# A change to a kernel

A Trainium2 kernel in Tile. Each change is traced through the code before it is run; then its result is given, and at the end why.

## The inputs

From the reference program:

~~~python
D_MODEL = 1024
BATCH = 1
SEQ = 256
DEPTH = 2
GRID_W = 64
CTX_LEN = 256
N_MIXERS = 2
N_A = (DEPTH + 1) // 2
N_B = DEPTH // 2
MLA_HEADS = 8
QK_NOPE = 128
QK_ROPE = 64
V_DIM = 128
QK_DIM = QK_NOPE + QK_ROPE
Q_LORA = 384
KV_LORA = 256
ROPE_THETA = 10000.0
Q_BLOCK = 128
GM_CHUNK = 128
GM_GROUPS = 8
GM_HALF = 2 * D_MODEL
GM_GROUP_DIM = GM_HALF // GM_GROUPS
FFN_HIDDEN = 4 * D_MODEL
N_MOD = 6
EPS = 1e-6
REL_BUCKETS = 32
REL_MAX_EXACT = 16
REL_MAX_DIST = 128
ATTN_HEADS = 8
GLA_HEADS = 4
GLA_DK = 64
GLA_DV = 128
GLA_RANK = 16
GLA_TAU = 16.0
GLA_CHUNK = 64
SWA_HEADS = ATTN_HEADS
SWA_KV_HEADS = 2
SWA_DH = 64
SWA_WINDOW = 128
MOBA_HEADS = ATTN_HEADS
MOBA_KV_HEADS = 2
MOBA_DH = 128
MOBA_BLOCK = 256
MOBA_TOPK = 3
MOBA_Q_CHUNK = 32
A_WIDTH = GLA_HEADS * GLA_DV
B_WIDTH = SWA_HEADS * SWA_DH
C_WIDTH = MOBA_HEADS * MOBA_DH
EVEN_WIDTH = A_WIDTH + B_WIDTH
EVEN_COLS = 2832
ODD_SPLITS = (C_WIDTH, MOBA_KV_HEADS * MOBA_DH, MOBA_KV_HEADS * MOBA_DH, C_WIDTH)
def setup_inputs(seed=0):
    out = dict(first_inputs(seed))
    for name, value in second_inputs(seed + 1).items():
        if name != "x":
            out[name + "_2"] = value
    return out
def setup_inputs(seed=0):
    import zlib
    import numpy as np
    out = dict(_drawn_inputs(seed))
    spreads = {}
    factors = {'ctx': 2.887,
     'norm_mix_g': 2.79,
     'mla_q_a_norm': 8.0,
     'mla_kv_a_norm': 8.0,
     'mla_q_norm': 8.0,
     'mla_k_norm': 8.0,
     'gm_ln_g': 4.91,
     'gm_ln_b': 8.0,
     'gm_bs': 4.926,
     'norm_gain_2': 3.822,
     'final_gain_2': 2.902,
     'rel_bias_2': 3.108,
     'gla_b_up_2': 3.451,
     'gla_norm_gain_2': 8.0,
     'swa_sinks_2': 8.0}
    for name, (base, spread) in spreads.items():
        noise = np.random.default_rng([zlib.crc32(name.encode()), seed]).standard_normal(out[name].shape)
        drawn = base * np.exp(spread * noise) if base else spread * noise
        out[name] = __import__('jax').numpy.asarray(drawn.astype(out[name].dtype))
    for name, factor in factors.items():
        out[name] = (out[name] * factor).astype(out[name].dtype)
    return out
~~~

## The kernel

This version passes the check below. Parts that the changes do not touch are left out, as marked.

~~~python
import math
from contextlib import ExitStack
import numpy as np
import concourse.bass as bass
import concourse.tile as tile
from concourse import mybir
from concourse._compat import with_exitstack
from concourse.masks import make_identity
F32 = mybir.dt.float32
F32R = mybir.dt.float32r
I32 = mybir.dt.int32
BF16 = mybir.dt.bfloat16
AF = mybir.ActivationFunctionType
ALU = mybir.AluOpType
AX = mybir.AxisListType
PSUM = bass.MemoryType.PSUM
DRAM = bass.MemoryType.DRAM
P = 128
D = 1024
S = 256
EPS = 1e-6
SLOT = 1024
# ... lines 23 to 28 stand in the diff
        self.items = []
        self.n_dma = 0
        self.n_prep = 0
# ... lines 32 to 35 left out
        self.limit = 1 << 30
# ... lines 37 to 41 left out
    def raw_item(self, ap, a, b, fn):
        self.items.append(("a", ap, a, b, fn))
# ... lines 44 to 48 left out
        t = self.raw.tile([P, SLOT], F32, name="raw", tag="raw")
# ... lines 50 to 61 left out
            hi = self.hi.tile([P, SLOT], F32R, name="whi", tag="whi")
# ... lines 63 to 72 left out
    def start(self):
        while self.n_dma < min(len(self.items), N_RAW):
            self._dma()
    def upto(self, i):
        while self.n_prep <= min(i, len(self.items) - 1):
            self._prep()
    def get(self, held=0):
        w = self.n_get
        self.n_get += 1
        i = self.order[w]
        first = self.order[w - held]
        last = min(w + AHEAD, len(self.order) - 1, w - held + N_SPLIT - 1)
        self.upto(i)
        self.upto(min(self.order[last], self.limit))
        return self.parts.pop(i)
@with_exitstack
def fused_kernel(ctx: ExitStack, tc: tile.TileContext, a, out):
    nc = tc.nc
    pe, act, dve, pool = nc.tensor, nc.scalar, nc.vector, nc.gpsimd
    const = ctx.enter_context(tc.tile_pool(name="const", bufs=1))
    keep = ctx.enter_context(tc.tile_pool(name="keep", bufs=1))
    rawp = ctx.enter_context(tc.tile_pool(name="rawp", bufs=N_RAW))
# ... lines 95 to 102 stand in the diff
        return accp.tile([P, 512], F32, name="acc", tag="acc")
    def wk():
        return wkp.tile([P, 512], F32, name="wk", tag="wk")
    def small(n, name, dt=F32):
        return sm.tile([P, n], dt, name=name, tag=name)
    def mm(o, l, r, start, stop_):
        pe.matmul(o, l, r, start=start, stop=stop_)
    def mm3(o, l, r, start, stop_):
        mm(o, l[0], r[0], start, False)
        mm(o, l[0], r[1], False, False)
        mm(o, l[1], r[0], False, stop_)
    def split(src, hi, lo):
        act.activation(out=hi, in_=src, func=AF.Copy)
        dve.tensor_tensor(out=lo, in0=src, in1=hi.bitcast(F32), op=ALU.subtract)
    def stt(o, i0, sc, i1, op0, op1, **kw):
        dve.scalar_tensor_tensor(out=o, in0=i0, scalar=sc, in1=i1, op0=op0, op1=op1, **kw)
    def tt(o, i0, i1, op):
        dve.tensor_tensor(out=o, in0=i0, in1=i1, op=op)
    def ts(o, i, s1, s2, op0, op1):
        dve.tensor_scalar(out=o, in0=i, scalar1=s1, scalar2=s2, op0=op0, op1=op1)
    def ts1(o, i, s1, op0):
# ... lines 124 to 158 stand in the diff
            ("mla_kv_a_norm", 2), ("gm_ln_g", 16), ("mla_q_norm", 1), ("mla_k_norm", 1)]]
    col = {}
    with tc.tile_pool(name="vecp", bufs=1) as vecp:
        for i, group in enumerate(VEC):
# ... lines 163 to 165 left out
            for nm, cnt in group:
                src = a[nm]
                if nm in ("mla_q_norm", "mla_k_norm"):
                    src = src[:, 0:P]
                elif len(src.shape) == 2:
                    src = src.rearrange("l (k p) -> (l k) p", p=P)
                else:
                    src = src.rearrange("(k p) -> k p", p=P)
# ... lines 174 to 180 left out
            for nm, cnt in group:
                col[nm] = c[:, r:r + cnt]
                r += cnt
    ada_b = [col["ada_b"][:, i * 48:(i + 1) * 48] for i in range(2)]
    gmix = [col["norm_mix_g"][:, i * 8:(i + 1) * 8] for i in range(2)]
    gffn = [col["norm_ffn_g"][:, i * 8:(i + 1) * 8] for i in range(2)]
    g2 = [col["norm_gain_2"][:, i * 8:(i + 1) * 8] for i in range(2)]
    qag, kvag = col["mla_q_a_norm"], col["mla_kv_a_norm"]
    st = Stream(nc, rawp, hip, lop)
# ... lines 190 to 242 stand in the diff
                st.upto(st.n_prep)
# ... lines 244 to 253 stand in the diff
        n, done = len(weights), 0
        for i, w in enumerate(weights):
            while done < len(e) and done * n <= i * len(e):
                st.items.append(e[done])
                done += 1
            st.weight(*w)
        for x in e[done:]:
# ... lines 261 to 278 stand in the diff
    add(w_ + grid(a["gm_w_in"][0], D, 0, 2048), [(1, 2), (1, 3)])
    add(grid(a["gm_w_out"][0], 2048, 0, D), [(1, 4)])
    add(grid(a["ffn_w1"][1], D, 0, 4096), [(1, 5)])
    add(grid(a["ffn_w2"][1], 4096, 0, D))
    we, wd = a["w_in_even_2"][0], a["w_in_odd_2"][0]
    EV_NAT = [(512, 352), (864, 352), (1216, 336)]
    add([(cols(we, k, 2, c0, cn), 2, cn) for c0, cn in EV_NAT for k in range(0, 8, 2)])
    add(grid(we, D, 256, 512) + grid(we, D, 2064, 2320) + grid(we, D, 2320, 2832) + grid(we, D, 0, 256)
        + grid(we, D, 1552, 2064))
# ... lines 288 to 290 left out
    def finish_tile(k, ps, g, nstat):
        xk = xT[:, k, :]
        if g is not None:
            stt(xk, ps, g[:, k:k + 1], xk, ALU.mult, ALU.add)
        else:
            tt(xk, xk, ps, ALU.add)
        sq = sm.tile([P, S], F32, name="sqx", tag="sqx")
        act.activation(out=sq, in_=xk, func=AF.Square)
        mm(nstat[:, 0:S], ones, sq, k == 0, k == 7)
    def new_stat():
        return stp.tile([P, 512], F32, name="stat", tag="stat")
    def out_proj(kt, rhs, finish):
        for j in range(4):
            y = [acc(), acc()]
            for b in range(kt // 4):
                w = st.get()
                for i in range(2):
                    c = slice(i * P, (i + 1) * P)
                    for k in range(4):
                        kk = b * 4 + k
                        mm3(y[i][:, 0:S], (w[0][:, k, c], w[1][:, k, c]), rhs(kk), kk == 0, kk == kt - 1)
            for i in range(2):
                finish(2 * j + i, y[i][:, 0:S])
    def modulated(stat, scale, shift, hT):
        rb = sm.tile([P, S], F32, name="rstd", tag="rstd", bufs=1)
        rsqrt(rb, stat[:, 0:S], S, 1.0 / D)
        for k in range(8):
            t = sm.tile([P, S], F32, name="modt", tag="modt")
            hi, lo = hT[0][:, k, :], hT[1][:, k, :]
            stt(t, xT[:, k, :], scale[:, k:k + 1], rb, ALU.mult, ALU.mult)
            act.activation(out=hi, in_=t, func=AF.Identity, bias=shift[:, k:k + 1])
            stt(lo, t, shift[:, k:k + 1], hi.bitcast(F32), ALU.add, ALU.subtract)
    def transposed_pair(rhs):
        ws = [st.get(), st.get(1)]
        o = wk()
        for i in range(2):
            c = slice(i * P, (i + 1) * P)
            for k in range(8):
                w = ws[k // 4]
# ... lines 330 to 359 stand in the diff
            ropek = [m0.tile([P, 2, 64], F32, name=f"ropek{i}") for i in range(2)]
            pool.dma_start(out=cosn, in_=a["cos"].rearrange("(t p) d -> p t d", p=P))
# ... lines 362 to 389 stand in the diff
                    sv = sinn[:, t, :].rearrange("p (g h e) -> p g h e", g=2, h=2)
                    gv = g.rearrange("p (g h e) -> p g h e", g=2, h=2)
# ... lines 392 to 439 stand in the diff
                for t in range(2):
                    for k in range(2):
                        kk = k2 * 2 + k
                        tok = slice(t * P, (t + 1) * P)
                        mm3(qa[t][:, 0:384], (hx[0][:, kk, tok], hx[1][:, kk, tok]),
                            (w[0][:, k, :], w[1][:, k, :]), kk == 0, kk == 7)
            for k in range(2):
# ... lines 447 to 578 stand in the diff
            h, t = units[u]
            o = wk()
            for j in range(4):
                pe.transpose(o[:, j * P:(j + 1) * P], e[:, j * P:(j + 1) * P], ident)
            if t == 0:
                PT[h] = m2p.tile([P, 4, S], F32, name="pT", tag="pT")
# ... lines 585 to 615 stand in the diff
                a_scores(u + 2)
            a_trans(u)
            if u % 2 == 0 and u > 0:
                a_out(u // 2 - 1)
# ... lines 620 to 626 stand in the diff
    def ffn(i, stat):
        hT = new_hT()
        ada_need(i, 3, 4)
        modulated(stat, mod[i, 4], mod[i, 3], hT)
        with ExitStack() as es:
            fp = es.enter_context(tc.tile_pool(name=f"ffn{i}", bufs=2))
            f1 = es.enter_context(tc.tile_pool(name=f"ffnh{i}", bufs=1))
            hid = [f1.tile([P, 32, S], F32R, name=f"hid{j}") for j in range(2)]
            for g in range(16):
# ... lines 636 to 638 left out
                hh = hid[0][:, 2 * g:2 * g + 2].rearrange("p h t -> p (h t)")
# ... lines 640 to 648 left out
    stat = ffn(0, stat)
# ... lines 650 to 652 left out
    with ExitStack() as es:
        gp = es.enter_context(tc.tile_pool(name="gp", bufs=2))
# ... lines 655 to 723 left out
        stat = new_stat()
        out_proj(16, lambda k: (ug[0][:, k], ug[1][:, k]), lambda k, ps: finish_tile(k, ps, mod[1, 2], stat))
    NB = 384
# ... lines 727 to 729 left out
    with tc.tile_pool(name="brp", bufs=1) as brp:
        rel = brp.tile([33, 8], F32, name="rel")
        tab = brp.tile([33, 2 * NB], F32, name="tab")
# ... lines 733 to 744 left out
        for c0, off in ((0, NB), (P, P), (2 * P, 0)):
# ... lines 746 to 752 left out
    stat = ffn(1, stat)
# ... lines 754 to 762 left out
    def head_softmax(o, h, own_first, scale, pool_, sink=None):
# ... lines 764 to 767 left out
        nm = small(2, "nm2")
# ... lines 769 to 787 left out
        for j, src in enumerate((2, 1, 0) if own_first else (2, 0, 1)):
            pe.transpose(o[:, j * P:(j + 1) * P], s[:, src * P:(src + 1) * P], ident)
        pt = pool_.tile([P, NB], F32, name="hpt", tag="hpt", bufs=3)
# ... lines 791 to 798 left out
            t = sm.tile([P, S], F32, name="modt", tag="modt")
# ... lines 800 to 803 left out
        rb = pool_.tile([P, S], F32, name="rb")
# ... lines 805 to 813 left out
    with ExitStack() as es:
        ep = es.enter_context(tc.tile_pool(name="ep", bufs=1))
        e2 = es.enter_context(tc.tile_pool(name="e2", bufs=2))
# ... lines 817 to 832 left out
        rb, rc, rs = row_factors(stat, ep, 0.125)
# ... lines 834 to 856 left out
        kn = ep.tile([P, 2, 256], F32, name="knat")
# ... lines 858 to 862 left out
        for i in range(2):
# ... lines 864 to 866 left out
            act.activation(out=g, in_=g, func=AF.Silu)
        adT = ep.tile([32, S], F32, name="adT")
        pool.memset(adT, 1.0)
        o = wk()
        for t in range(2):
            pe.transpose(o[0:16, t * P:(t + 1) * P], adn[:, t, :], ident)
        act.activation(out=adT[0:16, :], in_=o[0:16, 0:S], func=AF.Copy)
        z = wk()
        for t in range(2):
# ... lines 876 to 882 stand in the diff
        stt(laf, z, 0.0, z2, ALU.min, ALU.subtract)
        bT = wk()
        for dt_ in range(2):
            for t in range(2):
                mm(bT[:, dt_ * S + t * P:dt_ * S + (t + 1) * P], la[:, t, dt_ * P:(dt_ + 1) * P], U, True, True)
        dif = wk()
        for t in range(2):
            mm(dif[:, t * 256:(t + 1) * 256], V, la[:, t, :], True, True)
        eb = ep.tile([P, 2, S], F32, name="eb")
# ... lines 892 to 899 stand in the diff
        tt(ebr, eb, rb2, ALU.mult)
        tt(kdf, kdf, kn.rearrange("p t d -> p (t d)"), ALU.mult)
        kT = wk()
        for dt_ in range(2):
            for t in range(2):
# ... lines 905 to 911 stand in the diff
        bkT = ep.tile([P, 2, S], F32, name="bkT")
        for t in range(2):
            kv2 = kbv[:, t, 0:128].rearrange("p (g d) -> p g d", g=2)
            for i in range(2):
                pool.tensor_copy(out=kdup[:, t, :, i * 64:(i + 1) * 64], in_=kv2)
        o = wk()
        for g in range(2):
            for t in range(2):
                pe.transpose(o[:, g * S + t * P:g * S + (t + 1) * P], kdup[:, t, g, :], ident)
# ... lines 921 to 996 left out
        sc = {0: swa_s(0), 1: swa_s(1)}
# ... lines 998 to 1013 left out
                tmp = sm.tile([P, S], F32, name="modt", tag="modt")
                tt(tmp, ops[:, 0:S], bgT[:, h // 2, :], ALU.mult)
                split(tmp, cT[0][:, 4 + h // 2], cT[1][:, 4 + h // 2])
        stat = new_stat()
        out_proj(8, lambda k: (cT[0][:, k], cT[1][:, k]), lambda k, ps: finish_tile(k, ps, None, stat))
    with ExitStack() as es:
        op_ = es.enter_context(tc.tile_pool(name="op", bufs=1))
        o2 = es.enter_context(tc.tile_pool(name="o2", bufs=2))
        hT = gained(g2[1])
        rb, rc, rs = row_factors(stat, op_, 128.0 ** -0.5)
# ... lines 1024 to 1048 left out
        sc = {0: mo_s(0), 1: mo_s(1)}
# ... lines 1050 to 1059 left out
            tmp = sm.tile([P, S], F32, name="modt", tag="modt")
# ... lines 1061 to 1069 left out
            xg = sm.tile([P, S], F32, name="modt", tag="modt")
# ... lines 1071 to 1073 left out
                    xn[t][k // 4] = wk() if k else stp.tile([P, 512], F32, name="stat", tag="stat") if t else wk()
# ... lines 1075 to 1094 left out
    inv = (10000.0 ** (-np.arange(0, 32, 2, dtype=f) / f(32))).astype(f)
# ... lines 1096 to 1102 left out
    tab = np.zeros((33, 768), f)
# ... lines 1104 to 1107 left out
    same = s // 64 == t // 64
# ... lines 1109 to 1132 left out
~~~

## The check

Each version is built for the chip and then run in the instruction-level simulator with its race detector on. The run must end, and the outputs must be finite and agree with the reference within bounds. A version can fail by a data race, a semaphore race, a deadlock, NaN or inf, wrong values, a read of memory that it has not written, or a refusal by the build. The simulator fills memory that was never written with NaN and refuses most reads of bytes that still belong to an earlier tile. Tile gives a tile its slot at its first write; tiles of one tag take their slots in the order in which the code first writes them, while other ready work may be reordered; a deadlock over slots is found when the kernel is built.

## Change 1, to the kernel above

~~~diff
--- before.py
+++ after.py
@@ -23,6 +23,8 @@
 N_RAW = 5
 N_SPLIT = 6
 AHEAD = 3
+RS_MAGIC = -551520641.0
+RS_A, RS_B, RS_C, RS_M = -2.668206250168118, 3.2009214969751634, -6.9879606582847655, 0.14064561923549743
 class Stream:
     def __init__(self, nc, raw, hi, lo):
         self.nc, self.raw, self.hi, self.lo = nc, raw, hi, lo
@@ -95,8 +97,8 @@
     hip = ctx.enter_context(tc.tile_pool(name="hip", bufs=N_SPLIT))
     lop = ctx.enter_context(tc.tile_pool(name="lop", bufs=N_SPLIT))
     sm = ctx.enter_context(tc.tile_pool(name="sm", bufs=2))
-    accp = ctx.enter_context(tc.tile_pool(name="accp", bufs=4, space=PSUM))
-    wkp = ctx.enter_context(tc.tile_pool(name="wkp", bufs=3, space=PSUM))
+    accp = ctx.enter_context(tc.tile_pool(name="accp", bufs=3, space=PSUM))
+    wkp = ctx.enter_context(tc.tile_pool(name="wkp", bufs=4, space=PSUM))
     stp = ctx.enter_context(tc.tile_pool(name="stp", bufs=1, space=PSUM))
     dram = ctx.enter_context(tc.tile_pool(name="dram", bufs=1, space=DRAM))
     def acc():
@@ -124,35 +126,40 @@
         dve.tensor_scalar(out=o, in0=i, scalar1=s1, scalar2=None, op0=op0)
     def rsqrt(o, ss, n, inv, mul=1.0, pool_=None):
         pool_ = pool_ or sm
-        v = pool_.tile([P, n], F32, name="rv", tag=f"rv{n > 8}")
-        t = pool_.tile([P, n], F32, name="rt", tag=f"rt{n > 8}")
-        y = pool_.tile([P, n], I32, name="ry", tag=f"ry{n > 8}")
-        ts(v, ss, inv, EPS, ALU.mult, ALU.add)
-        ts(y, v.bitcast(I32), -0.5, 1597463007.0, ALU.mult, ALU.add)
+        v = pool_.tile([P, n], F32, name="rv", tag=f"rv{n > 16}")
+        t = pool_.tile([P, n], F32, name="rt", tag=f"rt{n > 16}")
+        y = pool_.tile([P, n], I32, name="ry", tag=f"ry{n > 16}")
+        sc = 1.0 / (RS_M * mul) ** 2
+        ts(v, ss, inv * sc, EPS * sc, ALU.mult, ALU.add)
+        ts(y, v.bitcast(I32), -0.5, RS_MAGIC, ALU.mult, ALU.add)
         yf = y.bitcast(F32)
-        z = 1.0
-        for _ in range(3):
+        def w():
             if n == 1:
                 stt(t, yf, v, yf, ALU.mult, ALU.mult)
             else:
                 tt(t, yf, yf, ALU.mult)
                 tt(t, t, v, ALU.mult)
-            stt(yf, t, -3.0 * z * z, yf, ALU.add, ALU.mult)
-            z = -2.0 * z * z * z
-        ts1(o, yf, mul / z, ALU.mult)
+        w()
+        stt(t, t, RS_A, t, ALU.add, ALU.mult)
+        stt(yf, t, RS_B, yf, ALU.add, ALU.mult)
+        w()
+        stt(o, t, RS_C, yf, ALU.add, ALU.mult)
     def square_sum(src, dst):
         j = sm.tile([P, D], BF16, name="junk", tag="junk", bufs=1)
         n = src.shape[-1]
         act.activation(out=j[:, :n], in_=src, func=AF.Square, accum_out=dst)
-    cc = const.tile([P, 8, 2], F32, name="cc")
+    cc = const.tile([P, 8, 32], F32, name="cc")
+    pool.memset(cc, 0.0)
     craw = const.tile([P, 2, 8], F32, name="craw")
     nc.sync.dma_start(out=craw[:, 0, :], in_=a["c"].rearrange("o (p j) -> p (o j)", j=8))
     nc.sync.dma_start(out=craw[:, 1, :], in_=a["c_ctx"].rearrange("(p j) -> p j", j=8))
-    act.activation(out=cc.rearrange("p j s -> p s j"), in_=craw, func=AF.Silu)
+    act.activation(out=cc[:, :, 0:2].rearrange("p j s -> p s j"), in_=craw, func=AF.Silu)
     ident = const.tile([P, P], F32, name="ident")
     make_identity(nc, ident)
     ones = const.tile([P, P], F32, name="ones")
     pool.memset(ones, 1.0)
+    sel = const.tile([P, 2], F32, name="sel")
+    dve.tensor_reduce(out=sel, in_=ident.rearrange("p (q r) -> p r q", q=4)[:, 0:2, :], axis=AX.X, op=ALU.add)
     xT = keep.tile([P, 8, S], F32, name="xT")
     VEC = [[("ada_b", 96)],
            [("norm_mix_g", 16), ("norm_ffn_g", 16), ("norm_gain_2", 16), ("final_gain_2", 8), ("mla_q_a_norm", 3),
@@ -190,53 +197,38 @@
     def cols(w, k0, kn, c0, cn):
         return w[k0 * P:(k0 + kn) * P, c0:c0 + cn].rearrange("(k p) n -> p k n", p=P)
     adw = [a["ada_w"][i].rearrange("(p j) n -> p j n", j=8) for i in range(2)]
-    ada_ps = {}
-    def first_ada(chunk, k):
-        def fn(v):
-            if chunk == 0:
-                ada_ps[k] = wk()
-            o = ada_ps[k]
-            for j in range(8):
-                mm(o[0:2, chunk * P:(chunk + 1) * P], cc[:, j, :], v[:, j, :], j == 0, j == 7)
-        return fn
     ada_acc = {}
     ada_pending = []
-    mod, half_done = {}, set()
-    def ada_mac(i, chunk, half, j2):
+    mod = {}
+    def ada_mac(i, chunk, j):
         def fn(v):
-            if j2 == 0:
+            if j == 0:
                 if len(ada_pending) > 1:
                     ada_drain(1)
-                t = keep.tile([P, 512], F32, name="adaacc", tag="adaacc", bufs=2)
-                ada_acc[i, chunk, half] = t
+                t = keep.tile([P, D], F32, name="adaacc", tag="adaacc", bufs=2)
+                ada_acc[i, chunk] = t
                 ts1(t, v[:, 0, :], cc[:, 0, 0:1], ALU.mult)
             else:
-                t = ada_acc[i, chunk, half]
-                stt(t, v[:, 0, :], cc[:, j2, 0:1], t, ALU.mult, ALU.add)
-            stt(t, v[:, 1, :], cc[:, j2 + 1, 0:1], t, ALU.mult, ALU.add)
-            if j2 == 6:
-                ada_pending.append((i, chunk, half))
+                t = ada_acc[i, chunk]
+                stt(t, v[:, 0, :], cc[:, j, 0:1], t, ALU.mult, ALU.add)
+            if j == 7:
+                ada_pending.append((i, chunk))
         return fn
     def ada_drain(n=99):
         while ada_pending and n > 0:
             n -= 1
-            i, chunk, half = ada_pending.pop(0)
-            t = ada_acc.pop((i, chunk, half))
-            o = wk()
-            for k in range(4):
+            i, chunk = ada_pending.pop(0)
+            t = ada_acc.pop((i, chunk))
+            o = wk()
+            for k in range(8):
                 mm(o[:, k:k + 1], t[:, k * P:(k + 1) * P], ones[:, 0:1], True, True)
-            if half == 0:
-                mod[i, chunk] = const.tile([P, 8], F32, name=f"mod{i}_{chunk}")
-                half_done.add((i, chunk))
-            else:
-                half_done.discard((i, chunk))
-            ks = slice(half * 4, half * 4 + 4)
-            c = mod[i, chunk][:, ks]
-            tt(c, o[:, 0:4], ada_b[i][:, chunk * 8 + half * 4:chunk * 8 + half * 4 + 4], ALU.add)
+            c = const.tile([P, 8], F32, name=f"mod{i}_{chunk}")
+            mod[i, chunk] = c
+            tt(c, o[:, 0:8], ada_b[i][:, chunk * 8:chunk * 8 + 8], ALU.add)
             if chunk in (1, 4):
-                stt(c, c, 1.0, (gmix[i] if chunk == 1 else gffn[i])[:, ks], ALU.add, ALU.mult)
+                stt(c, c, 1.0, gmix[i] if chunk == 1 else gffn[i], ALU.add, ALU.mult)
     def ada_need(i, *chunks):
-        while any((i, c) not in mod or (i, c) in half_done for c in chunks):
+        while any((i, c) not in mod for c in chunks):
             if ada_pending:
                 ada_drain(1)
             else:
@@ -244,10 +236,8 @@
     def ada_items(lst):
         r = []
         for i, chunk in lst:
-            for half in range(2):
-                c0 = chunk * D + half * 512
-                for j in range(0, 8, 2):
-                    r.append(("a", adw[i][:, j:j + 2, c0:c0 + 512], 2, 512, ada_mac(i, chunk, half, j)))
+            for j in range(8):
+                r.append(("a", adw[i][:, j:j + 1, chunk * D:(chunk + 1) * D], 1, D, ada_mac(i, chunk, j)))
         return r
     def add(weights, extra=()):
         e = ada_items(extra)
@@ -261,18 +251,14 @@
             st.items.append(x)
     def grid(w, rows, c0, c1, kt=4, cn=256):
         return [(cols(w, k, kt, c, cn), kt, cn) for c in range(c0, c1, cn) for k in range(0, rows // P, kt)]
-    for k in range(8):
-        for chunk in (0, 1):
-            st.raw_item(adw[0][:, :, chunk * D + k * P:chunk * D + (k + 1) * P], 8, P, first_ada(chunk, k))
-        if k == 0:
-            add([(cols(a["mla_wkv_a"][0], k2, 2, 0, 320), 2, 320) for k2 in range(0, 8, 2)])
+    add([(cols(a["mla_wkv_a"][0], k2, 2, 0, 320), 2, 320) for k2 in range(0, 8, 2)])
     add([(cols(a["mla_wq_a"][0], k2, 2, 0, 384), 2, 384) for k2 in range(0, 8, 2)])
-    w_ = []
-    for p in range(4):
-        w_ += [(cols(a["mla_wq_b"][0], 0, 2, p * 384, 384), 2, 384), (cols(a["mla_wq_b"][0], 2, 1, p * 384, 384), 1, 384),
-               (cols(a["mla_wkv_b"][0], 0, 2, p * 512, 512), 2, 512)]
-    add(w_, [(0, 2), (0, 3), (0, 4)])
-    add(grid(a["mla_wo"][0], D, 0, D))
+    wq = [[(cols(a["mla_wq_b"][0], 0, 2, p * 384, 384), 2, 384), (cols(a["mla_wq_b"][0], 2, 1, p * 384, 384), 1, 384)]
+          for p in range(4)]
+    wkv = [[(cols(a["mla_wkv_b"][0], 0, 2, p * 512, 512), 2, 512)] for p in range(4)]
+    add(wkv[0] + wq[0])
+    add(wq[1] + wq[2] + wq[3] + wkv[1] + wkv[2] + wkv[3], [(0, 2), (0, 3)])
+    add(grid(a["mla_wo"][0], D, 0, D), [(0, 4)])
     add(grid(a["ffn_w1"][0], D, 0, 4096), [(0, 5), (1, 0)])
     add(grid(a["ffn_w2"][0], 4096, 0, D), [(1, 1)])
     w_ = [(cols(a["gm_w_in"][0], k, 2, 2048 + n * 512, 512), 2, 512) for n in range(4) for k in range(0, 8, 2)]
@@ -330,30 +316,42 @@
                 mm3(o[:, i * S:(i + 1) * S], (w[0][:, k % 4, c], w[1][:, k % 4, c]), (rhs[0][:, k], rhs[1][:, k]),
                     k == 0, k == 7)
         return o
-    st.start()
     with ExitStack() as es:
         m1 = es.enter_context(tc.tile_pool(name="m1", bufs=1))
         cqT = [m1.tile([P, 3, S], F32R, name=f"cqT{i}") for i in range(2)]
         ckT = [m1.tile([P, 2, 512], F32R, name=f"ckT{i}") for i in range(2)]
         kpe = m1.tile([P, 4, 64], F32, name="kpe")
         sspe = m1.tile([P, 4], F32, name="sspe")
+        rk = m1.tile([P, 4], F32, name="rk")
+        rq = m1.tile([P, 2], F32, name="rq")
+        rq2 = m1.tile([P, 2], F32, name="rq2")
         ropeq = [m1.tile([P, 2, 64], F32, name=f"ropeq{i}") for i in range(2)]
         qk1 = m1.tile([P, 1], F32, name="qk1")
         tt(qk1, col["mla_q_norm"], col["mla_k_norm"], ALU.mult)
-        def rope(dst, src, tab, t, heads):
-            b = lambda ap: ap.unsqueeze(1).to_broadcast([P, heads, 16])
-            tmp = sm.tile([P, heads, 64], F32, name=f"rtmp{heads}", tag="rtmp", bufs=1)
-            for g in range(2):
-                for h in range(2):
-                    o0, s0 = g * 32 + h * 16, g * 32 + (1 - h) * 16
-                    tt(tmp[:, :, o0:o0 + 16], src[:, :, s0:s0 + 16], b(tab[1][:, t, o0:o0 + 16]), ALU.mult)
-            tt(dst, src, tab[0][:, t, :].unsqueeze(1).to_broadcast([P, heads, 64]), ALU.mult)
-            tt(dst, dst, tmp, ALU.add)
+        def rope(dst, src, tab, t, heads, rot):
+            b = lambda ap, n: ap.unsqueeze(1).to_broadcast([P, heads] + n)
+            g = lambda ap: ap.rearrange("p h (g f e) -> p h g f e", g=2, f=2)
+            tg = tab[1][:, t, :].rearrange("p (g f e) -> p g f e", g=2, f=2)
+            for f in range(2):
+                tt(g(rot)[:, :, :, f], g(src)[:, :, :, 1 - f], b(tg[:, :, f], [2, 16]), ALU.mult)
+            tt(dst, src, b(tab[0][:, t, :], [64]), ALU.mult)
+            tt(dst, dst, rot, ALU.add)
+        def gained_split(o, g, hi, lo):
+            act.activation(out=hi, in_=o, func=AF.Copy, scale=g)
+            stt(lo, o, g, hi.bitcast(F32), ALU.mult, ALU.subtract)
         with ExitStack() as e0:
             m0 = e0.enter_context(tc.tile_pool(name="m0", bufs=1))
             xc = m0.tile([P, 4, D], F32, name="xc")
-            nc.scalar.dma_start(out=xc[:, 0:2], in_=a["x"][0].rearrange("(t p) d -> p t d", p=P))
-            nc.scalar.dma_start(out=xc[:, 2:4], in_=a["ctx"][0].rearrange("(t p) d -> p t d", p=P))
+            for t4 in range(4):
+                nc.scalar.dma_start(out=xc[:, t4], in_=a["x" if t4 < 2 else "ctx"][0, t4 % 2 * P:(t4 % 2 + 1) * P, :])
+            adr = {}
+            def ada_dma(k):
+                adr[k] = m0.tile([P, 8, 2, P], F32, name="adr", tag="adr", bufs=3)
+                for chunk in range(2):
+                    nc.sync.dma_start(out=adr[k][:, :, chunk], in_=adw[0][:, :, chunk * D + k * P:chunk * D + (k + 1) * P])
+            for k in range(3):
+                ada_dma(k)
+            st.start()
             cosn = m0.tile([P, 2, 64], F32, name="cosn")
             sinn = m0.tile([P, 2, 64], F32, name="sinn")
             gpe = m0.tile([P, 2, 64], F32, name="gpe")
@@ -362,28 +360,57 @@
             pool.dma_start(out=sinn, in_=a["sin"].rearrange("(t p) d -> p t d", p=P))
             for i, nm in enumerate(("mla_q_norm", "mla_k_norm")):
                 pool.dma_start(out=gpe[:, i, :], in_=a[nm][0:1, 128:192].to_broadcast([P, 64]))
-            nT = m0.tile([P, 8, 512], F32, name="nT")
+            nx = m0.tile([P, 4, D], F32, name="nx")
             hx = [m0.tile([P, 8, S], F32R, name=f"hx{i}") for i in range(2)]
             rr = m0.tile([P, 4], F32, name="rr")
             ss4 = m0.tile([P, 4], F32, name="ss4")
-            for hf in range(2):
-                for t in range(2):
-                    square_sum(xc[:, hf * 2 + t, :], ss4[:, hf * 2 + t:hf * 2 + t + 1])
-                rsqrt(rr[:, hf * 2:hf * 2 + 2], ss4[:, hf * 2:hf * 2 + 2], 2, 1.0 / D)
-            def to_T(src, dst, t4):
-                for k4 in range(2):
-                    o = wk()
-                    for k in range(4):
-                        kk = k4 * 4 + k
-                        pe.transpose(o[:, k * P:(k + 1) * P], src[:, kk * P:(kk + 1) * P], ident)
-                    act.activation(out=dst[:, k4 * 4:k4 * 4 + 4, t4 * P:(t4 + 1) * P],
-                                   in_=o.rearrange("p (k t) -> p k t", k=4), func=AF.Copy)
             for t4 in range(4):
-                if t4 < 2:
-                    to_T(xc[:, t4], xT, t4)
-                ts1(xc[:, t4], xc[:, t4], rr[:, t4:t4 + 1], ALU.mult)
-                to_T(xc[:, t4], nT, t4)
-            for dst, gi in ((ropeq, 0), (ropek, 1)):
+                c = slice(t4, t4 + 1)
+                square_sum(xc[:, t4, :], ss4[:, c])
+                rsqrt(rr[:, c], ss4[:, c], 1, 1.0 / D)
+                ts1(nx[:, t4], xc[:, t4], rr[:, c], ALU.mult)
+            kva = [acc(), acc(), acc(), stp.tile([P, 512], F32, name="stat", tag="stat")]
+            wkv = None
+            for k in range(8):
+                w = adr.pop(k)
+                o = wk()
+                for j in range(8):
+                    q = slice(j % 4 * 32, j % 4 * 32 + 32)
+                    mm(o[q, 0:S], cc[:, j, :], w[:, j].rearrange("p c n -> p (c n)"), j < 4, j >= 4)
+                if k + 3 < 8:
+                    ada_dma(k + 3)
+                m2 = m0.tile([P, S], F32, name="m2", tag="m2", bufs=2)
+                act.activation(out=m2, in_=o[:, 0:S], func=AF.Copy)
+                o = wk()
+                for chunk in range(2):
+                    mm(o[:, chunk * 2:chunk * 2 + 2], m2[:, chunk * P:(chunk + 1) * P], sel, True, True)
+                mc = m0.tile([P, 4], F32, name="mc", tag="mc", bufs=2)
+                ts1(mc[:, 0:2], o[:, 0:2], ada_b[0][:, k:k + 1], ALU.add)
+                ts(mc[:, 2:4], o[:, 2:4], ada_b[0][:, 8 + k:9 + k], 1.0, ALU.add, ALU.add)
+                ts1(mc[:, 2:4], mc[:, 2:4], gmix[0][:, k:k + 1], ALU.mult)
+                o = wk()
+                for t4 in range(4):
+                    pe.transpose(o[:, t4 * P:(t4 + 1) * P], nx[:, t4, k * P:(k + 1) * P], ident)
+                hc = [m0.tile([P, S], F32R, name=f"hc{i}", tag=f"hc{i}", bufs=2) for i in range(2)]
+                for s_, (hi, lo) in enumerate(((hx[0][:, k, :], hx[1][:, k, :]), hc)):
+                    t = sm.tile([P, S], F32, name="modt", tag="modt")
+                    ts(t, o[:, s_ * S:(s_ + 1) * S], mc[:, 2 + s_:3 + s_], mc[:, s_:s_ + 1], ALU.mult, ALU.add)
+                    split(t, hi, lo)
+                if k % 2 == 0:
+                    wkv = st.get()
+                for t4 in range(4):
+                    tok = slice(t4 % 2 * P, (t4 % 2 + 1) * P)
+                    hk = [hx[i][:, k, tok] if t4 < 2 else hc[i][:, tok] for i in range(2)]
+                    mm3(kva[t4][:, 0:320], hk, (wkv[0][:, k % 2, :], wkv[1][:, k % 2, :]), k == 0, k == 7)
+            ssk = m0.tile([P, 4], F32, name="ssk")
+            ckn = m0.tile([P, 4, 256], F32, name="ckn")
+            rot = m0.tile([P, 1, 64], F32, name="rot")
+            for t4 in range(4):
+                dve.tensor_copy(out=ckn[:, t4, :], in_=kva[t4][:, 0:256])
+                square_sum(kva[t4][:, 0:256], ssk[:, t4:t4 + 1])
+                square_sum(kva[t4][:, 256:320], sspe[:, t4:t4 + 1])
+            rsqrt(rk, ssk, 4, 1.0 / 256)
+            for dst, gi in ((ropek, 1), (ropeq, 0)):
                 g = gpe[:, gi, :]
                 tt(dst[0], cosn, g.unsqueeze(1).to_broadcast([P, 2, 64]), ALU.mult)
                 for t in range(2):
@@ -392,48 +419,12 @@
                     dv = dst[1][:, t, :].rearrange("p (g h e) -> p g h e", g=2, h=2)
                     stt(dv[:, :, 0, :], sv[:, :, 0, :], -1.0, gv[:, :, 1, :], ALU.mult, ALU.mult)
                     tt(dv[:, :, 1, :], sv[:, :, 1, :], gv[:, :, 0, :], ALU.mult)
-            kva = [acc() for _ in range(4)]
-            wkv = None
-            for k in range(8):
-                st.limit = 2 * k + 1 + (4 if k > 0 else 0)
-                st.upto(st.limit)
-                m2 = m0.tile([2, S], F32, name="m2", tag="m2", bufs=2)
-                act.activation(out=m2, in_=ada_ps.pop(k)[0:2, 0:S], func=AF.Copy)
-                o = wk()
-                for chunk in range(2):
-                    pe.transpose(o[:, chunk * 2:chunk * 2 + 2], m2[:, chunk * P:(chunk + 1) * P], ident[0:2, 0:2])
-                mc = m0.tile([P, 4], F32, name="mc", tag="mc", bufs=2)
-                ts1(mc[:, 0:2], o[:, 0:2], ada_b[0][:, k:k + 1], ALU.add)
-                ts(mc[:, 2:4], o[:, 2:4], ada_b[0][:, 8 + k:9 + k], 1.0, ALU.add, ALU.add)
-                ts1(mc[:, 2:4], mc[:, 2:4], gmix[0][:, k:k + 1], ALU.mult)
-                hc = [m0.tile([P, S], F32R, name=f"hc{i}", tag=f"hc{i}", bufs=2) for i in range(2)]
-                for s_, (hi, lo) in enumerate(((hx[0][:, k, :], hx[1][:, k, :]), hc)):
-                    t = sm.tile([P, S], F32, name="modt", tag="modt")
-                    ts(t, nT[:, k, s_ * S:(s_ + 1) * S], mc[:, 2 + s_:3 + s_], mc[:, s_:s_ + 1], ALU.mult, ALU.add)
-                    split(t, hi, lo)
-                if k % 2 == 0:
-                    wkv = st.get()
-                for t4 in range(4):
-                    tok = slice(t4 % 2 * P, (t4 % 2 + 1) * P)
-                    hk = [hx[i][:, k, tok] if t4 < 2 else hc[i][:, tok] for i in range(2)]
-                    mm3(kva[t4][:, 0:320], hk, (wkv[0][:, k % 2, :], wkv[1][:, k % 2, :]), k == 0, k == 7)
-            st.limit = 1 << 30
-            ssk = m0.tile([P, 4], F32, name="ssk")
-            rk = m0.tile([P, 4], F32, name="rk")
-            ckn = m0.tile([P, 4, 256], F32, name="ckn")
-            kraw = m0.tile([P, 2, 64], F32, name="kraw")
             for t4 in range(4):
-                square_sum(kva[t4][:, 0:256], ssk[:, t4:t4 + 1])
-                square_sum(kva[t4][:, 256:320], sspe[:, t4:t4 + 1])
-            rsqrt(rk, ssk, 4, 1.0 / 256)
-            for t4 in range(4):
-                act.activation(out=ckn[:, t4, :], in_=kva[t4][:, 0:256], func=AF.Copy, scale=rk[:, t4:t4 + 1])
+                src = kva[t4][:, 256:320]
                 if t4 < 2:
-                    act.activation(out=kraw[:, t4, :], in_=kva[t4][:, 256:320], func=AF.Copy)
+                    rope(kpe[:, t4:t4 + 1, :], src.unsqueeze(1), ropek, t4, 1, rot)
                 else:
-                    tt(kpe[:, t4, :], kva[t4][:, 256:320], gpe[:, 1, :], ALU.mult)
-            for t in range(2):
-                rope(kpe[:, t:t + 1, :], kraw[:, t:t + 1, :], ropek, t, 1)
+                    tt(kpe[:, t4, :], src, gpe[:, 1, :], ALU.mult)
             qa = [wk(), wk()]
             for k2 in range(4):
                 w = st.get()
@@ -447,132 +438,126 @@
                 o = acc()
                 for t4 in range(4):
                     pe.transpose(o[:, t4 * P:(t4 + 1) * P], ckn[:, t4, k * P:(k + 1) * P], ident)
-                tmp = m0.tile([P, 512], F32, name="tmp4", tag="tmp4", bufs=2)
-                ts1(tmp, o, kvag[:, k:k + 1], ALU.mult)
-                split(tmp, ckT[0][:, k, :], ckT[1][:, k, :])
+                gained_split(o, kvag[:, k:k + 1], ckT[0][:, k, :], ckT[1][:, k, :])
             ssq = m0.tile([P, 2], F32, name="ssq")
-            rq = m0.tile([P, 2], F32, name="rq")
             cqn = m0.tile([P, 2, 384], F32, name="cqn")
             for t in range(2):
+                act.activation(out=cqn[:, t, :], in_=qa[t][:, 0:384], func=AF.Copy)
                 square_sum(qa[t][:, 0:384], ssq[:, t:t + 1])
             rsqrt(rq, ssq, 2, 1.0 / 384)
-            for t in range(2):
-                act.activation(out=cqn[:, t, :], in_=qa[t][:, 0:384], func=AF.Copy, scale=rq[:, t:t + 1])
+            tt(rq2, rq, rq, ALU.mult)
             for k in range(3):
-                o = acc()
+                o = wk()
                 for t in range(2):
                     pe.transpose(o[:, t * P:(t + 1) * P], cqn[:, t, k * P:(k + 1) * P], ident)
-                tmp = m0.tile([P, 512], F32, name="tmp4", tag="tmp4", bufs=2)
-                ts1(tmp[:, 0:S], o[:, 0:S], qag[:, k:k + 1], ALU.mult)
-                split(tmp[:, 0:S], cqT[0][:, k, :], cqT[1][:, k, :])
+                gained_split(o[:, 0:S], qag[:, k:k + 1], cqT[0][:, k, :], cqT[1][:, k, :])
+            for t in range(2):
+                for k4 in range(2):
+                    o = wk()
+                    for k in range(4):
+                        kk = k4 * 4 + k
+                        pe.transpose(o[:, k * P:(k + 1) * P], xc[:, t, kk * P:(kk + 1) * P], ident)
+                    act.activation(out=xT[:, k4 * 4:k4 * 4 + 4, t * P:(t + 1) * P],
+                                   in_=o.rearrange("p (k t) -> p k t", k=4), func=AF.Copy)
         m2p = es.enter_context(tc.tile_pool(name="m2p", bufs=2))
         m3p = es.enter_context(tc.tile_pool(name="m3p", bufs=1))
-        oT = [m3p.tile([P, 8, S], F32R, name=f"oT{i}") for i in range(2)]
-        pair = {}
-        def pair_tiles(p):
-            d = {}
-            for i in range(2):
-                d["qn", i] = m2p.tile([P, 2, S], F32R, name=f"qn{i}", tag=f"qn{i}")
-                d["qp", i] = m2p.tile([P, S], F32R, name=f"qp{i}", tag=f"qp{i}")
-                d["kn", i] = m2p.tile([P, 2, 512], F32R, name=f"kn{i}", tag=f"kn{i}")
-                d["kp", i] = m2p.tile([P, 512], F32R, name=f"kp{i}", tag=f"kp{i}")
-            d["v"] = m2p.tile([P, 4, 2, P], F32, name="v", tag="v")
-            pair[p] = d
+        qn = [m3p.tile([P, 8, S], F32R, name=f"qn{i}") for i in range(2)]
+        qp = [m3p.tile([P, 4, S], F32R, name=f"qp{i}") for i in range(2)]
+        rqh = m3p.tile([P, 4, 2, 2], F32, name="rqh")
+        kv = {}
         def proj_q(p):
-            d = pair[p]
             wa, wb = st.get(), st.get(1)
-            ps = [acc(), acc()]
+            q = m2p.tile([P, 2, 2, 192], F32, name="q", tag="q")
+            ss = small(4, "ssqh")
             for t in range(2):
+                ps = acc()
                 tok = slice(t * P, (t + 1) * P)
                 for k in range(3):
                     w = (wa[0][:, k], wa[1][:, k]) if k < 2 else (wb[0][:, 0], wb[1][:, 0])
-                    mm3(ps[t][:, 0:384], (cqT[0][:, k, tok], cqT[1][:, k, tok]), w, k == 0, k == 2)
-            ss = small(4, "ssqh")
-            r = small(4, "rqh")
+                    mm3(ps[:, 0:384], (cqT[0][:, k, tok], cqT[1][:, k, tok]), w, k == 0, k == 2)
+                act.activation(out=q[:, t].rearrange("p h d -> p (h d)"), in_=ps[:, 0:384], func=AF.Copy)
+                for h in range(2):
+                    square_sum(ps[:, h * 192:(h + 1) * 192], ss[:, t * 2 + h:t * 2 + h + 1])
+            qr = m2p.tile([P, 2, 2, 64], F32, name="qr", tag="qr", bufs=1)
+            rot = m2p.tile([P, 2, 64], F32, name="rotq", tag="rotq", bufs=1)
             for t in range(2):
+                rope(qr[:, t], q[:, t, :, 128:192], ropeq, t, 2, rot)
+            o = wk()
+            for h in range(2):
+                for t in range(2):
+                    pe.transpose(o[:, (h * 2 + t) * P:(h * 2 + t + 1) * P], q[:, t, h, 0:128], ident)
+            gained_split(o, qk1, *[qn[i][:, 2 * p:2 * p + 2].rearrange("p h t -> p (h t)") for i in range(2)])
+            o = wk()
+            for t in range(2):
+                pe.transpose(o[:, t * P:(t + 1) * P], qr[:, t].rearrange("p h e -> p (h e)"), ident)
+            split(o[:, 0:S], qp[0][:, p], qp[1][:, p])
+            ssv = ss.rearrange("p (t h) -> p t h", t=2)
+            r = rqh[:, p]
+            tt(ssv, ssv, rq2.unsqueeze(2).to_broadcast([P, 2, 2]), ALU.mult)
+            rsqrt(r.rearrange("p t h -> p (t h)"), ss, 4, 1.0 / 192, mul=192.0 ** -0.5)
+            tt(r, r, rq.unsqueeze(2).to_broadcast([P, 2, 2]), ALU.mult)
+        def proj_kv(p):
+            w = st.get()
+            n = m2p.tile([P, 4, 2, 2, P], F32, name="kvn", tag="kvn")
+            ss = small(8, "ssk8")
+            r = small(8, "rk8")
+            for t4 in range(4):
+                ps = acc()
+                tok = slice(t4 * P, (t4 + 1) * P)
+                for k in range(2):
+                    mm3(ps, (ckT[0][:, k, tok], ckT[1][:, k, tok]), (w[0][:, k], w[1][:, k]), k == 0, k == 1)
+                act.activation(out=n[:, t4].rearrange("p h s d -> p (h s d)"), in_=ps, func=AF.Copy,
+                               scale=rk[:, t4:t4 + 1])
                 for h in range(2):
-                    square_sum(ps[t][:, h * 192:(h + 1) * 192], ss[:, t * 2 + h:t * 2 + h + 1])
-            rsqrt(r, ss, 4, 1.0 / 192, mul=192.0 ** -0.5)
-            qs = []
-            for t in range(2):
-                q = m2p.tile([P, 2, 192], F32, name=f"q{t}", tag=f"q{t}", bufs=1)
-                tt(q, ps[t][:, 0:384].rearrange("p (h d) -> p h d", h=2),
-                   r[:, t * 2:t * 2 + 2].unsqueeze(2).to_broadcast([P, 2, 192]), ALU.mult)
-                qr = m2p.tile([P, 2, 64], F32, name=f"qr{t}", tag=f"qr{t}", bufs=1)
-                rope(qr, q[:, :, 128:192], ropeq, t, 2)
-                qs.append((q, qr))
-            d["q"] = qs
-        def proj_kv(p, half):
-            d = pair[p]
-            if half == 0:
-                d["w"] = st.get()
-            w = d["w"]
-            ps = [acc(), acc()]
+                    square_sum(n[:, t4, h, 0], ss[:, t4 * 2 + h:t4 * 2 + h + 1])
+            s3 = ss.rearrange("p (t h) -> p t h", t=4)
+            tt(s3, s3, sspe.unsqueeze(2).to_broadcast([P, 4, 2]), ALU.add)
+            rsqrt(r, ss, 8, 1.0 / 192)
+            r3 = r.rearrange("p (t h) -> p t h", t=4).unsqueeze(3)
+            kr = m2p.tile([P, 4, 2, 64], F32, name="kr", tag="kr")
+            for t4 in range(4):
+                for h in range(2):
+                    act.activation(out=n[:, t4, h, 0], in_=n[:, t4, h, 0], func=AF.Copy,
+                                   scale=r[:, t4 * 2 + h:t4 * 2 + h + 1])
+            tt(kr, kpe.unsqueeze(2).to_broadcast([P, 4, 2, 64]), r3.to_broadcast([P, 4, 2, 64]), ALU.mult)
+            kv[p] = {"n": n, "kr": kr}
+        def trans_k(p):
+            d = kv[p]
             for i in range(2):
-                tok = slice((half * 2 + i) * P, (half * 2 + i + 1) * P)
-                for k in range(2):
-                    mm3(ps[i], (ckT[0][:, k, tok], ckT[1][:, k, tok]), (w[0][:, k], w[1][:, k]), k == 0, k == 1)
-            ss = small(4, "ssk4")
-            r = small(4, "rk4")
-            for i in range(2):
-                for h in range(2):
-                    square_sum(ps[i][:, h * 256:h * 256 + 128], ss[:, i * 2 + h:i * 2 + h + 1])
-            for i in range(2):
-                ts1(ss[:, i * 2:i * 2 + 2], ss[:, i * 2:i * 2 + 2], sspe[:, half * 2 + i:half * 2 + i + 1], ALU.add)
-            rsqrt(r, ss, 4, 1.0 / 192)
-            for i in range(2):
-                t4 = half * 2 + i
-                v = ps[i].rearrange("p (h e) -> p h e", h=2)
-                rb = r[:, i * 2:i * 2 + 2].unsqueeze(2)
-                k = m2p.tile([P, 2, 128], F32, name=f"k{t4}", tag=f"k{t4}", bufs=1)
-                tt(k, v[:, :, 0:128], rb.to_broadcast([P, 2, 128]), ALU.mult)
-                kr = m2p.tile([P, 2, 64], F32, name=f"kr{t4}", tag=f"kr{t4}", bufs=1)
-                tt(kr, kpe[:, t4, :].unsqueeze(1).to_broadcast([P, 2, 64]), rb.to_broadcast([P, 2, 64]), ALU.mult)
-                act.activation(out=d["v"][:, t4], in_=v[:, :, 128:256], func=AF.Copy)
-                d["k", t4] = (k, kr)
-        def proj_T(p):
-            d = pair[p]
+                d["kn", i] = m2p.tile([P, 2, 512], F32R, name=f"kn{i}", tag=f"kn{i}")
+                d["kp", i] = m2p.tile([P, 512], F32R, name=f"kp{i}", tag=f"kp{i}")
             for h in range(2):
                 o = wk()
                 for t4 in range(4):
-                    pe.transpose(o[:, t4 * P:(t4 + 1) * P], d["k", t4][0][:, h, :], ident)
+                    pe.transpose(o[:, t4 * P:(t4 + 1) * P], d["n"][:, t4, h, 0], ident)
                 split(o, d["kn", 0][:, h, :], d["kn", 1][:, h, :])
             o = wk()
             for t4 in range(4):
-                pe.transpose(o[:, t4 * P:(t4 + 1) * P], d["k", t4][1].rearrange("p h e -> p (h e)"), ident)
+                pe.transpose(o[:, t4 * P:(t4 + 1) * P], d["kr"][:, t4].rearrange("p h e -> p (h e)"), ident)
             split(o, d["kp", 0], d["kp", 1])
-            o = wk()
-            for h in range(2):
-                for t in range(2):
-                    pe.transpose(o[:, (h * 2 + t) * P:(h * 2 + t + 1) * P], d["q"][t][0][:, h, 0:128], ident)
-            tmp = m2p.tile([P, 512], F32, name="tmp4", tag="tmp4", bufs=1)
-            ts1(tmp, o, qk1, ALU.mult)
-            split(tmp, d["qn", 0].rearrange("p h t -> p (h t)"), d["qn", 1].rearrange("p h t -> p (h t)"))
-            o = wk()
-            for t in range(2):
-                pe.transpose(o[:, t * P:(t + 1) * P], d["q"][t][1].rearrange("p h e -> p (h e)"), ident)
-            split(o[:, 0:S], d["qp", 0], d["qp", 1])
         units = [(h, t) for h in range(8) for t in range(2)]
         S_ps, P_sb, PT = {}, {}, {}
         def a_scores(u):
             h, t = units[u]
-            d, hh = pair[h // 2], h % 2
-            o = acc()
+            d, hh = kv[h // 2], h % 2
+            o = wk()
             tok = slice(t * P, (t + 1) * P)
             r = slice(hh * 64, hh * 64 + 64)
-            mm3(o, (d["qn", 0][:, hh, tok], d["qn", 1][:, hh, tok]), (d["kn", 0][:, hh], d["kn", 1][:, hh]),
-                True, False)
-            mm3(o, (d["qp", 0][r, tok], d["qp", 1][r, tok]), (d["kp", 0][r], d["kp", 1][r]), False, True)
+            mm3(o, (qn[0][:, h, tok], qn[1][:, h, tok]), (d["kn", 0][:, hh], d["kn", 1][:, hh]), True, False)
+            mm3(o, (qp[0][r, h // 2, tok], qp[1][r, h // 2, tok]), (d["kp", 0][r], d["kp", 1][r]), False, True)
             S_ps[u] = o
         def a_softmax(u):
             o = S_ps.pop(u)
+            h, t = units[u]
             nm = small(1, "nm")
+            r = rqh[:, h // 2, t, h % 2:h % 2 + 1]
             dve.tensor_reduce(out=nm, in_=o, axis=AX.X, op=ALU.max, negate=True)
+            tt(nm, nm, r, ALU.mult)
             e = m2p.tile([P, 512], F32, name="pr", tag="pr", bufs=3)
             s = small(1, "psum_")
-            act.activation(out=e, in_=o, func=AF.Exp, bias=nm, accum_out=s)
+            act.activation(out=e, in_=o, func=AF.Exp, bias=nm, scale=r, accum_out=s)
             dve.reciprocal(out=s, in_=s)
-            ts1(e, e, s, ALU.mult)
+            act.activation(out=e, in_=e, func=AF.Copy, scale=s)
             P_sb[u] = e
         def a_trans(u):
             e = P_sb.pop(u)
@@ -585,31 +570,27 @@
             tok = slice(t * P, (t + 1) * P)
             act.activation(out=PT[h][:, :, tok], in_=o.rearrange("p (k q) -> p k q", k=4), func=AF.Copy)
         def a_out(h):
-            d, hh = pair[h // 2], h % 2
+            d, hh = kv[h // 2], h % 2
             pt = PT.pop(h)
             o = acc()
             for j in range(4):
-                mm(o[:, 0:S], d["v"][:, j, hh], pt[:, j], j == 0, j == 3)
-            split(o[:, 0:S], oT[0][:, h], oT[1][:, h])
-        pair_tiles(0)
+                mm(o[:, 0:S], d["n"][:, j, hh, 1], pt[:, j], j == 0, j == 3)
+            split(o[:, 0:S], qn[0][:, h], qn[1][:, h])
+        proj_kv(0)
         proj_q(0)
-        proj_kv(0, 0)
-        proj_kv(0, 1)
-        proj_T(0)
+        trans_k(0)
         a_scores(0)
+        a_scores(1)
         a_softmax(0)
-        a_scores(1)
+        for p in range(1, 4):
+            proj_q(p)
         for u in range(16):
             p, i = u // 4, u % 4
             if p + 1 < 4:
                 if i == 0:
-                    pair_tiles(p + 1)
-                    proj_q(p + 1)
-                elif i == 1:
-                    proj_kv(p + 1, 0)
-                    proj_kv(p + 1, 1)
+                    proj_kv(p + 1)
                 elif i == 2:
-                    proj_T(p + 1)
+                    trans_k(p + 1)
             if u + 1 < 16:
                 a_softmax(u + 1)
             if u + 2 < 16:
@@ -620,7 +601,7 @@
         a_out(7)
         ada_need(0, 2)
         stat = new_stat()
-        out_proj(8, lambda k: (oT[0][:, k], oT[1][:, k]), lambda k, ps: finish_tile(k, ps, mod[0, 2], stat))
+        out_proj(8, lambda k: (qn[0][:, k], qn[1][:, k]), lambda k, ps: finish_tile(k, ps, mod[0, 2], stat))
     late = ctx.enter_context(tc.tile_pool(name="late", bufs=1))
     def new_hT():
         return [late.tile([P, 8, S], F32R, name=f"hT{i}", tag=f"hT{i}") for i in range(2)]
@@ -876,7 +857,9 @@
             mm(z[:, t * 256:(t + 1) * 256], adT[0:17, t * P:(t + 1) * P], wup, True, True)
         la = ep.tile([P, 2, 256], F32, name="la")
         laf = la.rearrange("p t d -> p (t d)")
-        z2 = ep.tile([P, 512], F32, name="z2")
+        kd = ep.tile([P, 2, 256], F32, name="kd")
+        kdf = kd.rearrange("p t d -> p (t d)")
+        z2 = kdf
         act.activation(out=z2, in_=z, func=AF.Abs)
         act.activation(out=z2, in_=z2, func=AF.Exp, scale=-1.0)
         act.activation(out=z2, in_=z2, func=AF.Ln, bias=1.0)
@@ -892,8 +875,6 @@
         ebf = eb.rearrange("p k t -> p (k t)")
         ebr = ep.tile([P, 2, S], F32, name="ebr")
         enb = ep.tile([P, 512], F32, name="enb")
-        kd = ep.tile([P, 2, 256], F32, name="kd")
-        kdf = kd.rearrange("p t d -> p (t d)")
         act.activation(out=ebf, in_=bT, func=AF.Exp)
         act.activation(out=enb, in_=bT, func=AF.Exp, scale=-1.0)
         act.activation(out=kdf, in_=dif, func=AF.Exp)
@@ -905,7 +886,7 @@
                 pe.transpose(kT[:, dt_ * S + t * P:dt_ * S + (t + 1) * P], kn[:, t, dt_ * P:(dt_ + 1) * P], ident)
         ke = ep.tile([P, 2, S], F32, name="ke")
         tt(ke.rearrange("p k t -> p (k t)"), kT, enb, ALU.mult)
-        qe = ep.tile([P, 2, S], F32, name="qe")
+        qe = ebr
         o = transposed_pair(hT)
         stt(qe.rearrange("p k t -> p (k t)"), o, 0.125, ebr.rearrange("p k t -> p (k t)"), ALU.mult, ALU.mult)
         kdup = ep.tile([P, 2, 2, P], F32, name="kdup")
~~~

### Trace

1. Hunks in order.
- Constants RS_*; `accp` 4→3 and `wkp` 3→4 banks; `stp` stays 1, total 8.
- `rsqrt`: new iteration, tag threshold n>16.
- `cc` becomes [P,8,32], zeroed; new `sel` [P,2].
- `first_ada` removed; `ada_mac` works on [P,1024] `adaacc`.
- Stream order changes; `st.start()` moves.
- `rope` takes `rot`; new `gained_split`.
- m0: `adr` (bufs 3), `nx`; `kva` is three `acc` plus `stat`; column-tiled ada matmuls; `rk`, `rq` applied later; `xT` written later.
- Attention: `qn`, `qp`, `rqh`, `kvn`, `kr`; scores move to `wk`; `oT` replaced by `qn`.
- GLA: `z2` aliases `kd`, `qe` aliases `ebr`.

2. Does `rsqrt` converge? Modulo 2^32, RS_MAGIC is 4294967296−551520641 = 3743446655; minus 2^31 that is 1595963007 = 1597463007−1500000. The result −0.5·bits+MAGIC is about −1.1e9, inside int32, so yf is minus a seed scaled by about 2^(−0.179) = 0.88. With w = y²v ≈ 0.78, t = w(w−2.668) = −1.4728, plus 3.2009 gives 1.728, times −0.883 gives −1.526. At w = 0.73: 1.786·0.854 = 1.526, so the map is flat. Second pass: w = 2.329 = 6.988/3, the stationary point; (2.329−6.988)(−1.526) = 7.110 = 1/0.140646. So o = v^(−1/2)/RS_M, and v = x/(RS_M·mul)² gives mul·x^(−1/2). The sign is positive and EPS is scaled along.

3. First ada, k=0. `mm(o[q, 0:S], cc[:, j, :], ..., j < 4, j >= 4)`: j=0..3 start quadrants 0..3 and j=4..7 add to them. The Trainium skill, PSUM — Partial Sum Buffer, states that a first matmul clears the bank only on the quadrants it writes, and that groups in different quadrants are independent. Output starts 0/32/64/96 are legal column tiles. All 128 partitions are written; columns 2..31 of `cc` are zero by `pool.memset(cc, 0.0)`. `sel[p,r]` sums `ident[p, 32q+r]`, so it is 1 where p%32 = r. `m2ᵀ·sel` sums the four quadrants: column 0 for c, column 1 for c_ctx, the layout `mc` already used. `ada_dma(k + 3)` follows the matmuls that free slot k%3; k=4 loads 7, the last.

4. PSUM slots in m0. `kva` holds 3 `acc` and 1 `stat` until `rope` and the `kpe` multiply read them. The next `acc()` is the `ckn` transpose, written after those reads. `qa` holds two `wk`; the `cqn` transposes use the two others, and `qa` is read earlier in code. No cycle forms.

5. Two engines on one bank: `dve.tensor_copy(out=ckn..., in_=kva[t4]...)` and `square_sum(kva[t4]...)`. Both touch one tile, and Tile serialises same-bank pairs of two engines within a tensor. In `gained_split`, `stt` reads `hi`, which orders it after the activation. `stt` has one PSUM tensor input, `o`; `rope` with a PSUM `src` has one per instruction too.

6. Is the deferred scaling right? `ckn` is now raw; `proj_kv` applies `scale=rk[:, t4:t4+1]` per token partition to both k and v, before `square_sum(n[:, t4, h, 0])`. Layout (h s d) is 2·2·128 = 512, matching the old `h*256` and `128:256` slices. `sspe` is added, unchanged. For q: `ss·rq2` is the sum of squares of the normalised q, and `r·rq` is the whole per-token factor, positive, so max commutes: bias −max·r, `scale=r`. `rqh[:, h//2, t, h%2]` matches `rqh[:, p]` as (t,h). `qn` is written in (h t tok) order, as `o` holds it. `rope`: `rot[g,f] = src[g,1−f]·tab1[g,f]`, the old o0/s0 pairing. Views have partition plus three free dimensions after fixing f; `kr` likewise.

7. `wk` slots in attention, 4 banks. After the prologue S1 is held (read by `a_softmax(1)` at u=0). `proj_q(1..3)` each take two short-lived `wk` tiles, freed by their own splits, with three slots available. `ada_drain` inside `st.get` takes one briefly. At u=2, S3 is held while `trans_k(1)` takes three tiles in turn; then S4 and `a_trans`. At u=14 no new scores arise. At most two scores plus one transient are live, so a slot always frees.

8. SBUF tags with bufs 2. `kvn`: kv(1) is written at u=0, beside kv0. `proj_kv(2)` at u=4 needs kv0's slot, whose last reader is `a_out(1)`, coded later in the same trip u=4. Does that cycle? The activation into `n` waits for `a_out(1)`, which needs `PT[1]` (finished at u=3) and an `acc`. `proj_kv(2)` takes `ps = acc()` four times before `a_out(1)` takes its own. Tiles of tag `acc` are first written in code order. With 3 slots, ps0, ps1 and ps2 fill them; each is released only by `act.activation(out=n[:, t4]..., in_=ps)`, which needs a `kvn` slot.

9. Which `kvn` slots exist at that point? kv0's `n` is read at `mm(o[:, 0:S], d["n"][:, j, hh, 1], ...)` in `a_out(0)` at u=2 and `a_out(1)` at u=4 (`u % 2 == 0 and u > 0`, argument u//2−1 = 1, pair 0). kv1's `n` is read until `a_out(3)` at u=8. `tag="kvn"` has no `bufs` override, so the pool's 2 apply. Both are held. The chain: the `acc` of `a_out(1)` comes after ps3 of `proj_kv(2)`; ps3 waits for a free `acc`; ps0..ps2 are freed only by writing the third `n`; that needs kv0's slot; that needs `a_out(1)`. The cycle closes on every schedule.

10. Why the old order escaped: `d["v"]` was first written at i==1 (u=5), after `a_out(1)` at u=4. The change moves that write to i==0 and ahead of the read, with four `acc` tiles against three slots. The printed loop tail `a_scores(u + 2)`, `a_trans(u)`, `a_out(u // 2 - 1)` confirms `a_out` comes last in the trip.

11. Remaining places. `kn`/`kp` of pair 2 are written at u=6; pair 0's last scores, unit 3, were coded at u=1. `a_out(h)` overwrites `qn[:, h]` at u=2h+2, after scores 2h+1 coded at u=2h−1. Stream order: 4 wkv_a, 4 wq_a, wkv0, wq0, wq1..3, wkv1..3, equal to the `get` order. `ada_mac` j=0 multiplies, j=1..7 add, with a 1×1024 item fitting SLOT; the eight one-column matmuls write disjoint columns and accumulate nothing. `xT` is written from unmodified `xc` before `finish_tile`. `z2` is last read by `stt(laf, z, 0.0, z2, ...)` before `kdf` is rewritten. Other readers of `ebr` and the body of `Stream` are left out. SBUF totals cannot be formed from the printed lines.

12. Weighing. The numerics, operands and aliases close. The one fault shown is the slot cycle between `kvn` and `acc` at u=4 (and again at u=8), certain because both tags allocate in code order. It is found at build time, before any simulated access. The forecast is a deadlock.

Verdict before the run: it deadlocks (chance of passing: 6 in 100).

### Result

The version deadlocked.

~~~text
DeadlockException: Deadlock detected!
Tile kvn_1586 (needed by I-1596, InstActivation from kernel.py::509) is waiting for a slot of tag 'kvn' (without tag= or offset=, a tile's tag is its name) of pool 'm2p' (bufs=2); all of that tag's slots are held by kvn_1385, kvn_877.
Tile whi_2117 (needed by I-2119, InstActivation from kernel.py::66) is waiting for a slot of tag 'whi' (without tag= or offset=, a tile's tag is its name) of pool 'hip' (bufs=6); all of that tag's slots are held by whi_1275, whi_1287, whi_1379, whi_1580, whi_1788, whi_2084.
Tile acc_1625 (needed by I-1626, InstMatmult from kernel.py::111) is waiting for a slot of tag 'acc' (without tag= or offset=, a tile's tag is its name) of pool 'accp' (bufs=3); all of that tag's slots are held by acc_1589, acc_1601, acc_1613.
Tile raw_2197 (needed by I-2198, InstDMACopy from kernel.py::53) is waiting for a slot of tag 'raw' (without tag= or offset=, a tile's tag is its name) of pool 'rawp' (bufs=5); all of that tag's slots are held by raw_1792, raw_2088, raw_2121, raw_2164, raw_2191.
Tile adaacc_2277 (needed by I-2278, InstTensorScalarPtr from kernel.py::126) is waiting for a slot of tag 'adaacc' (without tag= or offset=, a tile's tag is its name) of pool 'keep' (bufs=2); all of that tag's slots are held by adaacc_1179, adaacc_1375.
If the tiles on a line above must be live at the same time, raise bufs= for their tag or give some of them another tag.
  line 1110, in kernel: with tile.TileContext(nc) as tc:
~~~

## Trying a fix

Steps 8 to 10 found this fault. `kvn_1586` waits while `kvn_1385` and `kvn_877` hold both slots of `kvn`; `acc_1625` waits behind `acc_1589`, `acc_1601` and `acc_1613`. A repair must put `proj_kv(2)` after `a_out(1)`, and `proj_kv(3)` after `a_out(3)`.

~~~diff
--- before.py
+++ after.py
@@ -588,5 +588,5 @@
             p, i = u // 4, u % 4
             if p + 1 < 4:
-                if i == 0:
+                if i == 1:
                     proj_kv(p + 1)
                 elif i == 2:
~~~

`proj_kv` now comes at u=1, 5 and 9, after `a_out(1)` at u=4 and `a_out(3)` at u=8, so the reused `kvn` slot has no reader still to be coded. `trans_k` at u=2, 6 and 10 still follows it, ahead of the scores of its pair. The order of `st.get` calls and all tile sizes stay. The risk left is a second fault further on, in left-out readers of `acc`, `ebr` or SBUF totals; a pass is likely. Chance of passing: 86 in 100.

The patched version passed the check.

The run confirms that with `proj_kv` at `i == 1` the build ends and the check passes, which covers u=4 and u=8; the patched version was not run on a chip. The patch cures the fault. "A repair must put" is too strong: a third `kvn` buffer would also break this cycle, if SBUF has room (not run). Given up is the trip between `proj_kv` and `trans_k`.

## Why change 1 failed

The deciding rule is Tile's, as the check states it: a tile gets its slot at its first write, and tiles of one tag are first written in code order. Across two tags this closes a cycle when each waits for the other. The earlier kernel also called `a_out` last in the trip, but it first wrote `d["v"]` at `i == 1`, one trip after `a_out(1)`.

On a chip. The build stops while the instructions are being ordered, so no program exists and nothing reaches a chip.

The trace in hindsight. Steps 8 to 10 decided it, and they hold: they named `kvn` with two slots held and three `ps` tiles filling `acc`, as the message shows.

Step 10's count of four `acc` tiles against three slots holds, but a fourth slot alone would not be a cure: the four `ps` tiles would fill it, and `a_out(1)` would need a fifth and still wait (not run). The repeat at u=8 in step 12 was not reported, and the same one-line move removes it.

Step 11 left open the readers of `ebr`, the body of `Stream` and the SBUF totals, all resting on left-out lines. The patched version keeps them unchanged, so they pass the check, as do the numerics of steps 2, 3 and 6.

To carry over. When a change moves the first write of a rotating tile earlier in a pipelined loop, find the last reader of the tile whose slot it takes. If that reader is coded later and needs a slot of another tag that the blocked write's producers fill first, the build deadlocks.
